# A change to a kernel

A Trainium2 kernel in raw Bass. Each change is traced through the code before it is run; then its result is given, and at the end why.

## The inputs

From the reference program:

~~~python
D_MODEL = 1024
BATCH = 1
SEQ = 256
DEPTH = 2
MIX_WIDTH = D_MODEL
GMLP_WIDTH = MIX_WIDTH // 2
N_GMLP_HEADS = 8
GMLP_HEAD_DIM = GMLP_WIDTH // N_GMLP_HEADS
CHUNK = 128
DIFF_WIDTH = MIX_WIDTH - GMLP_WIDTH
N_DIFF_HEADS = 4
DIFF_V_DIM = DIFF_WIDTH // N_DIFF_HEADS
DIFF_HEAD_DIM = DIFF_V_DIM // 2
BLOCK_Q = 128
IN_WIDTH = 2 * GMLP_WIDTH + 3 * DIFF_WIDTH
D_FF = ((8 * D_MODEL // 3 + 127) // 128) * 128
N_EXPERTS = 8
TOP_K = 2
D_FF_EXPERT = D_FF
N_DENSE = (DEPTH + 1) // 2
N_MOE = DEPTH // 2
N_MOD = 6
EPS = 1e-6
kernel_name = "hybrid_gmlp_diffattn_moe_adaln"
_drawn_inputs = setup_inputs
def setup_inputs(seed: int = 0) -> dict:
    key = jax.random.key(seed)
    ks = jax.random.split(key, 32)
    f32 = jnp.float32
    nrm = lambda k, shape, s: jax.random.normal(k, shape, f32) * s
    D = D_MODEL
    return {
        "x": nrm(ks[0], (BATCH, SEQ, D), 1.0),
        "c": nrm(ks[1], (BATCH, D), 1.0),
        "w_ada": nrm(ks[2], (DEPTH, D, N_MOD * D), 0.5 * D ** -0.5),
        "b_ada": nrm(ks[3], (DEPTH, N_MOD * D), 0.02),
        "norm1_g": 1.0 + nrm(ks[4], (DEPTH, D), 0.02),
        "norm2_g": 1.0 + nrm(ks[5], (DEPTH, D), 0.02),
        "w_in": nrm(ks[6], (DEPTH, D, IN_WIDTH), D ** -0.5),
        "w_out": nrm(ks[7], (DEPTH, MIX_WIDTH, D), MIX_WIDTH ** -0.5),
        "gmlp_vnorm_g": 1.0 + nrm(ks[8], (DEPTH, GMLP_WIDTH), 0.02),
        "gmlp_ws": nrm(ks[9], (DEPTH, N_GMLP_HEADS, CHUNK, CHUNK), CHUNK ** -0.5),
        "gmlp_bs": 1.0 + nrm(ks[10], (DEPTH, N_GMLP_HEADS, CHUNK), 0.1),
        "lam_q1": nrm(ks[11], (DEPTH, DIFF_HEAD_DIM), 0.1),
        "lam_k1": nrm(ks[12], (DEPTH, DIFF_HEAD_DIM), 0.1),
        "lam_q2": nrm(ks[13], (DEPTH, DIFF_HEAD_DIM), 0.1),
        "lam_k2": nrm(ks[14], (DEPTH, DIFF_HEAD_DIM), 0.1),
        "diff_subln_g": 1.0 + nrm(ks[15], (DEPTH, DIFF_V_DIM), 0.02),
        "ffn_w_gate": nrm(ks[16], (N_DENSE, D, D_FF), D ** -0.5),
        "ffn_w_up": nrm(ks[17], (N_DENSE, D, D_FF), D ** -0.5),
        "ffn_w_down": nrm(ks[18], (N_DENSE, D_FF, D), D_FF ** -0.5),
        "w_router": nrm(ks[19], (N_MOE, D, N_EXPERTS), D ** -0.5),
        "moe_w_gate": nrm(ks[20], (N_MOE, N_EXPERTS, D, D_FF_EXPERT), D ** -0.5),
        "moe_w_up": nrm(ks[21], (N_MOE, N_EXPERTS, D, D_FF_EXPERT), D ** -0.5),
        "moe_w_down": nrm(ks[22], (N_MOE, N_EXPERTS, D_FF_EXPERT, D), D_FF_EXPERT ** -0.5),
        "final_g": 1.0 + nrm(ks[23], (D,), 0.02),
    }
def setup_inputs(seed=0):
    import zlib
    import numpy as np
    out = dict(_drawn_inputs(seed))
    spreads = {}
    factors = {'norm1_g': 7.039,
     'norm2_g': 3.762,
     'gmlp_vnorm_g': 8.0,
     'lam_q1': 4.446,
     'lam_k1': 4.929,
     'lam_q2': 6.103,
     'lam_k2': 5.383,
     'diff_subln_g': 25.076,
     'final_g': 8.525}
    for name, (base, spread) in spreads.items():
        noise = np.random.default_rng([zlib.crc32(name.encode()), seed]).standard_normal(out[name].shape)
        drawn = base * np.exp(spread * noise) if base else spread * noise
        out[name] = __import__('jax').numpy.asarray(drawn.astype(out[name].dtype))
    for name, factor in factors.items():
        out[name] = (out[name] * factor).astype(out[name].dtype)
    return out
~~~

## The kernel

This version passes the check below. Parts that the changes do not touch are left out, as marked.

~~~python
import math
from contextlib import ExitStack
import numpy as np
import concourse.bass as bass
from concourse import mybir
from concourse.alu_op_type import AluOpType as ALU
ACT = mybir.ActivationFunctionType
AX = mybir.AxisListType
F32 = mybir.dt.float32
F32R = mybir.dt.float32r
I32 = mybir.dt.int32
U32 = mybir.dt.uint32
P = 128
D = 1024
KT = D // P
SEQ = 256
NT = SEQ // P
# ... lines 18 to 26 left out
NE = 8
FB = 256
NBLK = FF // FB
CB = 512
# ... lines 31 to 38 left out
SPLITS_PER_BLOCK = 6
SLOTS = 96
ROUNDS_MAX = -(-SEQ // SLOTS)
EXPERT_CHUNKS = 3 * NBLK
EXPERT_SPLITS = SPLITS_PER_BLOCK * NBLK
# ... lines 44 to 89 left out
def trunk(nc, t, out):
# ... lines 91 to 101 left out
    S_OUT = [0, 0]
    S_FFN = S_OUT[0] + 4 * (D // CB)
    S_IN[1] = S_FFN + EXPERT_SPLITS
    S_OUT[1] = S_IN[1] + 4 * (INW // CB)
    S_MOE = S_OUT[1] + 4 * (D // CB)
    assert EXPERT_SPLITS % NB_MOE == 0 and NB_MOE == 2 * NB
    def split_in_block(b, q):
        return 0 + q if b == 0 else 4 + (b - 1) * 6 + q
# ... lines 110 to 112 left out
    with ctx:
# ... lines 114 to 200 left out
        gate_of = sb("gate_of", [P, NT, ROUNDS_MAX * NE], offset=o); o += NT * ROUNDS_MAX * NE * 4
# ... lines 202 to 204 left out
        rows_of = sb("rows_of", [P, NT, ROUNDS_MAX * NE + 1, 2], offset=o); o += NT * (ROUNDS_MAX * NE + 1) * 8
# ... lines 206 to 222 left out
        before = sb("before", [P, P], offset=o + FB * 4)
# ... lines 224 to 229 left out
        slot_of = sb("slot_of", [P, NT, ROUNDS_MAX * NE + 1], offset=o); o += 224
# ... lines 231 to 236 left out
        w12 = sb("w12", [P, NT, 2], offset=o); o += 32
        wsum = sb("wsum", [P, NT, 1], offset=o); o += 32
        hit = sb("hit", [P, NT, 2, NE], offset=o); o += NT * 2 * NE * 4
        mask = sb("mask", [P, NT, NE], offset=o); o += 64
        most = sb("most", [P, ROUNDS_MAX], offset=o); o += 32
        rounds_f = sb("rounds_f", [P, ROUNDS_MAX], offset=o); o += 32
# ... lines 243 to 245 left out
        def hi_of(s):
            if s < S_MOE:
                return w_hi[:, s % NB, :]
            b = (s - S_MOE) % NB_MOE
            return more_hi[:, b, :] if b < NB else w_hi[:, (s - NB_MOE) % NB, :]
        def lo_of(s):
            if s < S_MOE:
                return w_lo[:, s % NB, :]
            b = (s - S_MOE) % NB_MOE
# ... lines 255 to 285 left out
        def sum_bank(i):
# ... lines 287 to 289 left out
            if layer == 0 and (layer, j) in BESIDE_IN[layer][:3]:
                return bank[(2 * BESIDE_IN[layer].index((layer, j)) + 1) % 3]
# ... lines 292 to 294 left out
        def sem(name):
            return ctx.enter_context(nc.semaphore(name))
# ... lines 297 to 299 left out
        split_used = sem("split_used")
# ... lines 301 to 333 left out
        g_gelu = sem("g_gelu")
        u_out = sem("u_out")
        ws_mm = sem("ws_mm")
        ws_out = sem("ws_out")
        qk_mm = sem("qk_mm")
        qk_out_a = sem("qk_out_a")
        qk_out_v = sem("qk_out_v")
        vstat_done = sem("vstat_done")
        vstd_done = sem("vstd_done")
        vrstd_done = sem("vrstd_done")
        v_done = sem("v_done")
        vm_mm = sem("vm_mm")
        ua_done = sem("ua_done")
        v_step = sem("v_step")
        v_step2 = sem("v_step2")
        sc_mm = sem("sc_mm")
        negmax = sem("negmax")
        exp_done = sem("exp_done")
        a_done = sem("a_done")
        at_mm = sem("at_mm")
        at_out = sem("at_out")
        o_mm = sem("o_mm")
        o_out = sem("o_out")
        lam_step = sem("lam_step")
        lam_dots = sem("lam_dots")
        lam_exps = sem("lam_exps")
        osq_done = sem("osq_done")
        ostd_done = sem("ostd_done")
        ob_done = sem("ob_done")
        ys_done = sem("ys_done")
        x_step = sem("x_step")
        x_own = sem("x_own")
        out_tile = sem("out_tile")
        down_end = sem("down_end")
        dve_step = sem("dve_step")
        act_step = sem("act_step")
        gu_mm = sem("gu_mm")
        silu_done = sem("silu_done")
        act_done = sem("act_done")
        fT_mm = sem("fT_mm")
        fT_hi_done = sem("fT_hi_done")
        fT_lo_done = sem("fT_lo_done")
        h_sent = sem("h_sent")
        logitT_mm = sem("logitT_mm")
        logitT_out = sem("logitT_out")
        idx_mm = sem("idx_mm")
# ... lines 380 to 385 stand in the diff
        row_now = sem("row_now")
        gather_on = sem("gather_on")
        store_on = sem("store_on")
        yg_in = [sem(f"yg_in{a}") for a in range(NT)]
        y_clear = sem("y_clear")
        first_half = sem("first_half")
        mix_done = sem("mix_done")
        last_pick = sem("last_pick")
        put_mm = sem("put_mm")
        put_done = sem("put_done")
        y_gated = sem("y_gated")
        back_mm = sem("back_mm")
        r_mm = sem("r_mm")
        r_out = sem("r_out")
        logit_mm = sem("logit_mm")
        gap_done = sem("gap_done")
        gexp_done = sem("gexp_done")
        mask_done = sem("mask_done")
        count_mm = sem("count_mm")
        total_mm = sem("total_mm")
        rows_hi_done = sem("rows_hi_done")
        rows_lo_done = sem("rows_lo_done")
        row_no_done = sem("row_no_done")
        pick_mm = sem("pick_mm")
        first_rows = sem("first_rows")
        rounds_done = sem("rounds_done")
        pick_done = sem("pick_done")
        ga_mm = sem("ga_mm")
        ga_hi = sem("ga_hi")
        ga_lo = sem("ga_lo")
        m_sl = sem("m_sl")
        m_ac = sem("m_ac")
        m_tm = sem("m_tm")
        m_th = sem("m_th")
        m_tl = sem("m_tl")
        out_ready = sem("out_ready")
        out_sent = [sem(f"out_sent{a}") for a in range(NT)]
        def kview(ap):
            return ap.rearrange("(k p) n -> p k n", p=P)
        def chunk_source(c):
            kind, layer, j, half = c
            if kind == "ada":
                return kview(t["w_ada"][layer])[:, 4 * half:4 * half + 4, CB * j:CB * j + CB]
            if kind == "in":
                return kview(t["w_in"][layer])[:, 4 * half:4 * half + 4, CB * j:CB * j + CB]
            if kind == "out":
                return kview(t["w_out"][layer])[:, 4 * half:4 * half + 4, CB * j:CB * j + CB]
# ... lines 433 to 485 left out
        def _(sp):
# ... lines 487 to 491 left out
            for n, c in enumerate(STREAM):
                if n >= RING:
# ... lines 494 to 498 left out
                    for past in STREAM[max(n - RING, 0):ahead - RING + 1]:
                        if past[0] == "ada" and (past[1], past[2]) in ADA[:4]:
                            sp.wait_ge(start_read, 2 * ADA.index((past[1], past[2])) + past[3] + 1)
# ... lines 502 to 507 left out
            def load_expert(e, turn):
                for j, (kind, b) in enumerate(EXPERT):
# ... lines 510 to 512 left out
                    sp.wait_ge(split_done, turn * EXPERT_SPLITS + freed(ahead - RING, past))
                    sp.sem_inc(sp_turn, 1)
# ... lines 515 to 521 left out
            n_turns = sp.value_load(rounds[0:1, 0:1], min_val=NE, max_val=ROUNDS_MAX * NE)
# ... lines 523 to 531 left out
        def _(pool):
# ... lines 533 to 554 left out
            def shift_h(i, dst, piece, quarters=(0, 2)):
                for n in quarters:
# ... lines 557 to 559 left out
                    pool.tensor_tensor(dst[:, a, cols], dst[:, a, cols], mod[:, piece, cols], ALU.add).then_inc(h_done, 1)
# ... lines 561 to 568 left out
            def v_squares(layer):
                for a in range(NT):
# ... lines 571 to 573 left out
                    pool.tensor_tensor(vsq[:, a, :], va, va, ALU.mult).then_inc(v_step, 1)
                pool.wait_ge(vgain_in, 16 * (layer + 1))
                pool.wait_ge(a_done, NH * (layer + 1))
                for a in range(NT):
                    pool.wait_ge(v_step, NT * layer + a + 1)
                    va = z[:, a, GW:2 * GW]
                    pool.tensor_tensor(va, va, vgain[:, :], ALU.mult).then_inc(v_step2, 1)
            pool.wait_ge(consts, 6)
            for i, name in enumerate(("lam_q1", "lam_k1", "lam_q2", "lam_k2")):
                broadcast(lam_rows[:, i, :, :], t[name].rearrange("l n -> (l n)"), lam_in)
            load_mixer(0)
            pool.dma_start(w_route[:, :, :], t["w_router"][0].rearrange("(k p) e -> p k e", p=P)).then_inc(route_in, 16)
            shift_h(0, h_tok, SH1)
            load_gain(1)
            load_vgain(0)
            v_squares(0)
            load_gain(2)
            pool.wait_ge(h_scaled, 5)
            load_mixer(1)
            load_gain(3)
            load_vgain(1)
            v_squares(1)
            for a in range(NT):
                for n in (a, 2 + a):
                    wait_quarter(pool, (h_done, h_own), 3, n)
                pool.dma_start(h_rows[P * a:P * a + P, :], m_htok[:, a, :]).then_inc(h_sent, 16)
            pool.memset(raw_before[:, :], 1.0).then_inc(pool_step, 1)
            pool.memset(y_sb[:, :], 0.0).then_inc(pool_step, 1)
            pool.iota(slot_int[:, :], pattern=[[1, P]], base=0, channel_multiplier=0).then_inc(pool_step, 1)
            pool.iota(tok_int[:, 0, :], pattern=[[P, NT]], base=0, channel_multiplier=1).then_inc(pool_step, 1)
            pool.iota(tok_int[:, 1, :], pattern=[[2 * P, NT]], base=-2 * SEQ, channel_multiplier=2).then_inc(pool_step, 1)
            pool.iota(tok_int[:, 2, :], pattern=[[0, NT]], base=2 * SEQ, channel_multiplier=1).then_inc(pool_step, 1)
            pool.wait_ge(pool_step, 11)
            pool.affine_select(out=before[:, :], in_=raw_before[:, :], compare_op=ALU.is_gt, fill=0.0,
                               base=0, pattern=[[1, P]], channel_multiplier=-1).then_inc(consts, 1)
            pool.tensor_copy(slot_no[:, :], slot_int[:, :]).then_inc(consts, 1)
            pool.tensor_copy(tok_row[:, :, :], tok_int[:, :, :]).then_inc(consts, 1)
            load_gain(4)
            def gather_tokens(turn):
                pool.wait_ge(idx_done, turn + 1)
                pool.sem_inc(gather_on, 1)
                pool.indirect_dma_start(out=hg[0:SLOTS, :], out_offset=None, in_=h_rows,
                                        in_offset=bass.IndirectOffsetOnAxis(ap=idx[0:SLOTS, 0:1], axis=0))\
                    .then_inc(hg_in, 16)
            def store_output(turn):
                pool.wait_ge(y_out, turn * 2 + 2)
                pool.wait_ge(row_now, turn + 1)
                pool.sem_inc(store_on, 1)
                pool.indirect_dma_start(out=y_rows, out_offset=bass.IndirectOffsetOnAxis(ap=idx[0:SLOTS, 2:3], axis=0),
                                        in_=y_sb[0:SLOTS, :], in_offset=None).then_inc(y_sent, 16)
            pool.dma_start(y_rows[0:2 * SEQ, :].rearrange("(p r) d -> p r d", r=4),
                           y_sb[:, :].unsqueeze(1).to_broadcast([P, 4, D])).then_inc(y_clear, 16)
            pool.wait_ge(h_sent, 16 * NT)
            pool.wait_ge(y_clear, 16)
# ... lines 628 to 633 stand in the diff
                pool.sem_inc(y_free, 1)
                pool.wait_ge(ga_mm, i * 2 + 2)
                gather_tokens(i + 1)
            store_output(n_last)
# ... lines 638 to 643 stand in the diff
        def _(act):
            steps = [0]
            def then(ins):
                steps[0] += 1
                ins.then_inc(act_step, 1)
                act.wait_ge(act_step, steps[0])
            def split_hi(s, src, like, base=0):
                buffers = NB if s < S_MOE else NB_MOE
                if s >= NB:
                    act.wait_ge(split_used, base + (s - buffers + 1))
                act.activation(like(hi_of(s)), src, ACT.Copy).then_inc(hi_done, 1)
            def flat(ap):
                return ap
            def pairs(ap):
                return ap.rearrange("p (g n) -> p g n", g=2)
            def wait_chunk(kind, n, base=0):
                slot, count = slot_count(kind, n)
                act.wait_ge(chunk_in[slot], base + count)
            def std_of_rows(i, junk):
                for n, (a, half) in enumerate(BY_TILE):
                    if i == 0:
                        act.wait_ge(x_in, 16)
                    else:
                        wait_quarter(act, (x_step, x_own), i - 1, n)
                    cols = slice(CB * half, CB * half + CB)
                    then(act.activation(junk[:, a, cols], x[:, a, cols], ACT.Square, accum_out=ssq[:, half, a:a + 1]))
                    if half == 0:
                        then(act.activation(mean0[:, a:a + 1], ssq[:, 0, a:a + 1], ACT.Identity,
                                            bias=eps_col[:, 0:1], scale=1.0 / D))
                    else:
                        act.activation(std[:, a:a + 1], ssq[:, 1, a:a + 1], ACT.Sqrt, bias=mean0[:, a:a + 1],
                                       scale=1.0 / D).then_inc(std_done, 1)
            def row_square(i, a, half):
                wait_rows(act, (x_step, x_own), i - 1, a, half)
                cols = slice(CB * half, CB * half + CB)
                then(act.activation(junk[:, :], x[:, a, cols], ACT.Square, accum_out=ssq[:, half, a:a + 1]))
                if half == 0:
                    then(act.activation(mean0[:, a:a + 1], ssq[:, 0, a:a + 1], ACT.Identity,
                                        bias=eps_col[:, 0:1], scale=1.0 / D))
                else:
                    act.activation(std[:, a:a + 1], ssq[:, 1, a:a + 1], ACT.Sqrt, bias=mean0[:, a:a + 1],
                                   scale=1.0 / D).then_inc(std_done, 1)
            def router_rows(a, half):
                act.wait_ge(r_mm, 2 * a + half + 1)
                act.activation(r_hT[:, 4 * half:4 * half + 4, P * a:P * a + P],
                               bank[2 * a + half][:, :].rearrange("p (k n) -> p k n", k=4), ACT.Copy).then_inc(r_out, 1)
# ... lines 690 to 744 left out
            def gu_hi(b, q):
# ... lines 746 to 748 left out
                split_hi(S_FFN + split_in_block(b, q), gu_raw(n, q), pairs)
            act.wait_ge(silu_c_done, 1)
            act.activation(silu_b[:, :, :, :], silu_c[:, :].rearrange("p (h k) -> p h k", h=2)[:, :, 0:2]
                           .unsqueeze(3).to_broadcast([P, 2, 2, P]), ACT.Copy).then_inc(silu_b_done, 1)
            act.wait_ge(consts, 5)
            for layer in range(DEPTH):
# ... lines 755 to 774 left out
                def block_done(t):
                    if layer == 0:
                        act.wait_ge(in0_used, 2 * (t + 1))
                    else:
                        act.wait_ge(split_used, S_IN[layer] + 4 * (t + 1))
# ... lines 780 to 912 left out
                if layer == 0:
                    for b in range(NBLK + 1):
# ... lines 915 to 942 left out
                        if b < NBLK:
                            for a in range(NT):
                                if a == 0:
                                    act.wait_ge(gu_mm, b + 1)
                                else:
                                    act.wait_ge(split_used, S_FFN + split_in_block(b, 3) + 1)
# ... lines 949 to 966 left out
            def expert_out(turn):
                act.wait_ge(y_free, turn + 1)
                act.wait_ge(split_used, turn * EXPERT_SPLITS + S_MOE)
                for half in range(2):
                    act.activation(y_sb[0:SLOTS, CB * half:CB * half + CB], bank[half][0:SLOTS, :], ACT.Copy)\
                       .then_inc(y_out, 1)
            then(act.activation(scratch[:, :], eps_col[:, :], ACT.Silu))
            modulation_out()
            def first_hi(i):
                ring = i * (16 * EXPERT_CHUNKS // RING)
                n = N0 + EWHERE[("gate", 0)]
                wait_chunk("gate", n, ring)
                wait_chunk("up", n + 1, ring)
                for q in range(NB):
                    split_hi(S_MOE + split_in_block(0, q), gu_raw(n, q), pairs, i * EXPERT_SPLITS)
            first_hi(0)
            act.wait_ge(pick_mm, 1)
            act.activation(hg[0:SLOTS, 0:CB], bank[2][0:SLOTS, :], ACT.Copy).then_inc(first_rows, 1)
            gathered_hi(0)
            act.wait_ge(rounds_done, 2)
            n_last = act.value_load(rounds[0:1, 1:2], min_val=NE - 1, max_val=ROUNDS_MAX * NE - 1)
            def turn(i, last):
                ring = i * (16 * EXPERT_CHUNKS // RING)
                splits = i * EXPERT_SPLITS
                blocks = i * NBLK
                def silu_of(b):
                    act.wait_ge(split_used, splits + (S_MOE + split_in_block(b, 3) + 1))
                    act.activation(m_silu[0:SLOTS, :], bank[4 + b % 2][0:SLOTS, 0:FB], ACT.Silu).then_inc(m_sl, 1)
                def hidden_hi(b):
                    act.wait_ge(m_tm, blocks + (b + 1))
                    act.activation((mT_hi, mT_hi_end)[b // (NBLK - 1)][:, :], bank[6][:, FB * (b % 2):FB * (b % 2) + 2 * SLOTS], ACT.Copy).then_inc(m_th, 1)
                def down_hi(b, parts=range(2)):
                    n = N0 + EWHERE[("down", b)]
                    wait_chunk("down", n, ring)
                    for c in parts:
                        split_hi(S_MOE + down_split(b, c), down_raw(n, c), flat, splits)
                for b in range(NBLK):
                    n = N0 + EWHERE[("gate", b)]
                    if b:
                        wait_chunk("gate", n, ring)
                        wait_chunk("up", n + 1, ring)
                    for q in range(4):
                        if b or q >= NB:
                            split_hi(S_MOE + split_in_block(b, q), gu_raw(n, q), pairs, splits)
                        if b and q == SILU_AFTER[b]:
                            silu_of(b - 1)
                        if b == 0 and q == 2:
                            expert_out(i)
# ... lines 1015 to 1022 stand in the diff
                            act.activation(y_pairs[a][:, 0, cols], y_pairs[a][:, 0, cols], ACT.Copy,
                                           scale=w12[:, a, 0:1]).then_inc(first_half, 1)
                    if b:
                        down_hi(b - 1)
                        hidden_hi(b - 1)
                silu_of(NBLK - 1)
                down_hi(NBLK - 1, [0])
                hidden_hi(NBLK - 1)
                down_hi(NBLK - 1, [1])
                if last:
                    then(act.activation(scratch[:, :], eps_col[:, :], ACT.Sqrt))
                else:
                    gathered_hi(i + 1)
                    first_hi(i + 1)
            with act.Fori(0, n_last) as i:
                turn(i, False)
            turn(n_last, True)
            std_of_rows(2 * DEPTH, h_tok)
        @blk.vector
        def _(dve):
            steps = [0]
            def then(ins):
                steps[0] += 1
                ins.then_inc(dve_step, 1)
                dve.wait_ge(dve_step, steps[0])
            def split_lo(s, count, src, like, splits=0):
                dve.wait_ge(hi_done, splits + (s + 1))
                dve.tensor_tensor(like(lo_of(s)), src, like(hi_of(s).bitcast(F32)),
                                  ALU.subtract).then_inc(split_done, 1)
            def flat(ap):
                return ap
            def pairs(ap):
                return ap.rearrange("p (g n) -> p g n", g=2)
            ada_no = [0]
            ada_seen = [0]
            def modulation_out(upto_block=None):
                upto_block = ada_no[0] if upto_block is None else upto_block
                for i in range(ada_seen[0], upto_block):
                    layer, j = ADA[i]
                    src = sum_bank(i)
                    if is_scale(i):
                        dve.wait_ge(ada_mm, i + 1)
                        norm_no = 2 * layer + (j // 2 == SC2)
                        if norm_no == 0:
                            dve.wait_ge(gain0_in, 16)
                        else:
                            dve.wait_ge(gain_in, 16 * norm_no)
                        half = j % 2
                        dve.scalar_tensor_tensor(out=mod_block(i), in0=src[:, :], scalar=1.0,
                                                 in1=gain[:, CB * half:CB * half + CB], op0=ALU.add,
                                                 op1=ALU.mult).then_inc(ada_out, 1)
                        dve.wait_ge(ada_out, i + 1)
                        dve.sem_inc(gain_used, 1)
# ... lines 1076 to 1079 left out
            def ada_half(half, tiles=range(4)):
# ... lines 1081 to 1090 left out
                for q in tiles:
                    k = 4 * half + q
                    first = half == 0 and q == start
                    ins = dve.scalar_tensor_tensor(
                        out=acc, in0=raw[:, n % RING, CB * q:CB * q + CB], scalar=silu_c[:, k:k + 1],
                        in1=ada_bias[:, i % 2, :] if first else acc, op0=ALU.mult, op1=ALU.add)
# ... lines 1097 to 1106 left out
            def norm(i, a_piece, b_piece, dst, quarters=range(4)):
                order = BY_HALF if a_piece is not None else BY_TILE
                for n in quarters:
# ... lines 1110 to 1115 left out
                    dve.scalar_tensor_tensor(out=dst[:, a, cols], in0=x[:, a, cols], scalar=rstd[:, a:a + 1],
                                             in1=by, op0=ALU.mult, op1=ALU.mult)\
                       .then_inc(out_ready if a_piece is None else h_scaled, 1)
                    if b_piece is not None and n % 2:
                        dve.wait_ge(h_scaled, 4 * i + n + 1)
                        dve.tensor_tensor(dst[:, a, cols], dst[:, a, cols], mod[:, b_piece, cols], ALU.add).then_inc(h_own, 1)
# ... lines 1122 to 1127 left out
            def row_scaled(i, n, a, half, piece, dst):
                cols = slice(CB * half, CB * half + CB)
                wait_rows(dve, (x_step, x_own), i - 1, a, half)
                dve.tensor_tensor(dst[:, a, cols], x[:, a, cols], mod[:, piece, cols], ALU.mult).then_inc(h_scaled, 1)
            def row_norm(i, n, a, half, piece, dst):
# ... lines 1133 to 1137 left out
                dve.scalar_tensor_tensor(out=dst[:, a, cols], in0=dst[:, a, cols], scalar=rstd[:, a:a + 1],
                                         in1=mod[:, piece, cols], op0=ALU.mult, op1=ALU.add)\
                   .then_inc((h_done, h_own)[a], 1)
            def row_update(stage, order, n, src, piece):
# ... lines 1142 to 1149 left out
                dve.tensor_tensor(ys[:, n % 2, :], src[:, :], mod[:, piece, cols], ALU.mult).then_inc(ys_done, 1)
                dve.wait_ge(ys_done, 4 * stage + n + 1)
                dve.tensor_tensor(x[:, a, cols], x[:, a, cols], ys[:, n % 2, :], ALU.add).then_inc((x_step, x_own)[a], 1)
# ... lines 1153 to 1174 left out
            def gu_lo(b, q):
                n = WHERE[("gate", 0, b, 0)]
                split_lo(S_FFN + split_in_block(b, q), taken(n, q), gu_raw(n, q), pairs)
# ... lines 1178 to 1189 left out
            for layer in range(DEPTH):
# ... lines 1191 to 1193 left out
                def block_done(t):
                    if layer == 0:
                        dve.wait_ge(in0_used, 2 * (t + 1))
                    else:
                        dve.wait_ge(split_used, S_IN[layer] + 4 * (t + 1))
# ... lines 1199 to 1203 left out
                def lambda_dots():
                    dve.wait_ge(lam_in, 64)
                    for i in range(2):
                        then(dve.tensor_tensor(lam_rows[:, 2 * i, :, :], lam_rows[:, 2 * i, :, :],
                                               lam_rows[:, 2 * i + 1, :, :], ALU.mult))
                        dve.tensor_reduce(lam_sum[:, i, :], lam_rows[:, 2 * i, :, :], axis=AX.X, op=ALU.add)\
                           .then_inc(lam_step, 1)
                    dve.wait_ge(lam_step, 2)
                    dve.sem_inc(lam_dots, 1)
                def lambdas():
                    dve.wait_ge(lam_exps, 1)
                    then(dve.tensor_tensor(lam[:, :], lam_exp[:, 0, :], lam_exp[:, 1, :], ALU.subtract))
                    for i in range(DEPTH):
                        then(dve.tensor_scalar(lam[:, i:i + 1], lam[:, i:i + 1], 0.8 - 0.6 * math.exp(-0.3 * i), None, ALU.add))
                def mixer_rows():
                    for g in range(2):
                        dve.wait_ge(ws_mm, 2 * layer + g + 1)
                        dve.tensor_tensor(wsT[:, 4 * g:4 * g + 4, :],
                                          bank[4 + g][:, :].rearrange("p (g n) -> p g n", g=4),
                                          upto[:, :].unsqueeze(1).to_broadcast([P, 4, P]), ALU.mult).then_inc(ws_out, 1)
                    dve.wait_ge(mixer_in, 48 * (layer + 1))
                    lam_init = 0.8 - 0.6 * math.exp(-0.3 * layer)
                    then(dve.tensor_scalar(subln[:, :], subln[:, :], 1.0 - lam_init, None, ALU.mult))
                def gate_sums():
                    for a in range(NT):
                        dve.wait_ge(v_step, NT * layer + a + 1)
                        dve.tensor_reduce(gstat[:, NG * a:NG * a + NG], vsq[:, a, :].rearrange("p (g n) -> p g n", g=NG),
                                          axis=AX.X, op=ALU.add).then_inc(vstat_done, 1)
                def head_max(h):
# ... lines 1233 to 1240 left out
                    dve.tensor_scalar(st[:, 4:8], st[:, 0:4], -DH ** -0.5, None, ALU.mult).then_inc(negmax, 1)
                def head_maps(h):
# ... lines 1243 to 1245 left out
                    then(dve.tensor_tensor(st[:, 14:16], st[:, 14:16], lam[:, layer:layer + 1].to_broadcast([P, 2]), ALU.mult))
                    parts = [slice(0, P), slice(P, 3 * P)]
                    for a in range(NT):
                        ins = dve.tensor_scalar(prob(h, 1, parts[a]), prob(h, 1, parts[a]), st[:, 14 + a:15 + a], None, ALU.mult)
                        if a:
                            then(ins)
                    for a in range(NT):
                        ins = dve.scalar_tensor_tensor(out=prob(h, 0, parts[a]), in0=prob(h, 0, parts[a]),
                                                       scalar=st[:, 12 + a:13 + a], in1=prob(h, 1, parts[a]),
                                                       op0=ALU.mult, op1=ALU.subtract)
# ... lines 1256 to 1320 left out
                def gates_scaled():
                    dve.wait_ge(vrstd_done, layer + 1)
                    for a in range(NT):
                        dve.wait_ge(v_step2, NT * layer + a + 1)
                        vg = z[:, a, GW:2 * GW].rearrange("p (g n) -> p g n", g=NG)
                        dve.tensor_tensor(vg, vg, gstat[:, NG * a:NG * a + NG].unsqueeze(2).to_broadcast([P, NG, GD]),
                                          ALU.mult).then_inc(v_done, 1)
                def heads_scaled(pair):
# ... lines 1329 to 1333 left out
                    for a in range(NT):
                        for h in (2 * pair, 2 * pair + 1):
                            oh = z[:, a, 2 * GW + DV * h:2 * GW + DV * h + DV]
                            dve.scalar_tensor_tensor(out=oh, in0=oh, scalar=gstat[:, 48 + NH * a + h:49 + NH * a + h],
                                                     in1=subln[:, :], op0=ALU.mult, op1=ALU.mult).then_inc(ob_done, 1)
# ... lines 1339 to 1347 left out
                for half in range(2):
                    dve.wait_ge(vm_mm, 2 * layer + half + 1)
                    for g in range(4):
                        gg = 4 * half + g
                        ug = z[:, :, GD * gg:GD * gg + GD]
                        dve.scalar_tensor_tensor(out=ug, in0=bank[6 + half][:, 2 * GD * g:2 * GD * g + 2 * GD].rearrange("p (a n) -> p a n", a=NT),
                                                 scalar=bsT[:, gg:gg + 1], in1=ug, op0=ALU.add, op1=ALU.mult).then_inc(ua_done, 1)
# ... lines 1355 to 1359 left out
                def out_update(order, n):
                    a, half = order[n]
                    if half == 0:
                        dve.wait_ge(split_used, S_OUT[layer] + 6)
                    elif a == 0:
                        dve.wait_ge(out_tile, layer + 1)
                    else:
                        dve.wait_ge(split_used, S_OUT[layer] + 8)
# ... lines 1368 to 1375 left out
                if layer == 0:
# ... lines 1377 to 1397 left out
                    for b in range(NBLK + 1):
# ... lines 1399 to 1425 left out
                        if b < NBLK:
                            for a in range(NT):
                                dve.wait_ge(silu_done, NT * b + a + 1)
                                dve.tensor_tensor(f_act[:, a, :], f_silu[:, a, :], bank[4 + a][:, FB:2 * FB],
                                                  ALU.mult).then_inc(act_done, 1)
# ... lines 1431 to 1434 left out
                    def down_update(n):
                        if n < 3:
                            dve.wait_ge(down_end, n + 1)
                        else:
                            dve.wait_ge(split_used, S_FFN + EXPERT_SPLITS)
# ... lines 1440 to 1483 left out
            then(dve.tensor_tensor(hit[:, :, :, :], slot_no[:, 0:NE].unsqueeze(1).unsqueeze(1).to_broadcast([P, NT, 2, NE]),
                                   top_f[:, :, 0:2].unsqueeze(3).to_broadcast([P, NT, 2, NE]), ALU.is_equal))
            dve.tensor_tensor(mask[:, :, :], hit[:, :, 0, :], hit[:, :, 1, :], ALU.add).then_inc(mask_done, 1)
            dve.wait_ge(gexp_done, 1)
            then(dve.tensor_scalar(wsum[:, :, :], e2[:, :, :], 1.0, None, ALU.add))
            then(dve.reciprocal(w12[:, :, 0:1], wsum[:, :, :]))
            then(dve.tensor_tensor(w12[:, :, 1:2], e2[:, :, :], w12[:, :, 0:1], ALU.mult))
            then(dve.memset(rows_of[:, :, ROUNDS_MAX * NE, :], 0.0))
            then(dve.tensor_copy(rows_of[:, :, 0:ROUNDS_MAX * NE, 0],
                                 tok_row[:, 0, :].unsqueeze(2).to_broadcast([P, NT, ROUNDS_MAX * NE])))
            for again in range(ROUNDS_MAX):
                then(dve.tensor_tensor(rows_of[:, :, NE * again:NE * again + NE, 1], hit[:, :, 1, :],
                                       tok_row[:, 1, :].unsqueeze(2).to_broadcast([P, NT, NE]), ALU.add))
            dve.tensor_copy(idx[:, 2:3], tok_row[:, 2, 0:1]).then_inc(row_now, 1)
            dve.wait_ge(mask_done, 1)
            then(dve.memset(slot_of[:, :, ROUNDS_MAX * NE:ROUNDS_MAX * NE + 1], -1.0))
            dve.wait_ge(count_mm, 1)
            then(dve.scalar_tensor_tensor(out=slot_of[:, :, 0:NE],
                                          in0=bank[4][:, 32:32 + NT * NE].rearrange("p (a e) -> p a e", a=NT),
                                          scalar=1.0, in1=mask[:, :, :], op0=ALU.add, op1=ALU.mult))
            then(dve.tensor_scalar(slot_of[:, :, 0:NE], slot_of[:, :, 0:NE], -1.0, None, ALU.add))
# ... lines 1505 to 1508 left out
            def make_idx(turn):
# ... lines 1510 to 1516 left out
                dve.tensor_scalar(idx[0:SLOTS, 1:2], bank[7][0:SLOTS, 1:2], tok_row[0:SLOTS, 2, 0:1], None, ALU.add)\
# ... lines 1518 to 1525 left out
            for again in range(1, ROUNDS_MAX):
                then(dve.tensor_scalar(slot_of[:, :, NE * again:NE * again + NE], slot_of[:, :, 0:NE],
                                       -1.0 * SLOTS * again, None, ALU.add))
            dve.tensor_tensor(rows_of[:, :, 0:ROUNDS_MAX * NE, 1], rows_of[:, :, 0:ROUNDS_MAX * NE, 1],
                              slot_of[:, :, 0:ROUNDS_MAX * NE], ALU.subtract).then_inc(row_no_done, 1)
            dve.wait_ge(total_mm, 1)
            then(dve.reduce_max(most[:, 0:1], bank[5][:, 64:64 + NE], AX.X))
            for again in range(1, ROUNDS_MAX):
                then(dve.tensor_scalar(rounds_f[:, again:again + 1], most[:, 0:1], float(SLOTS * again), float(NE),
                                       ALU.is_gt, ALU.mult))
            then(dve.tensor_tensor(rounds_f[:, 0:1], rounds_f[:, 1:2], rounds_f[:, 2:3], ALU.add))
            dve.tensor_scalar(rounds[:, 0:1], rounds_f[:, 0:1], float(NE), None, ALU.add).then_inc(rounds_done, 1)
            dve.tensor_scalar(rounds[:, 1:2], rounds_f[:, 0:1], float(NE - 1), None, ALU.add).then_inc(rounds_done, 1)
            def first_lo(i, parts=range(NB)):
                n = N0 + EWHERE[("gate", 0)]
                for q in parts:
                    split_lo(S_MOE + split_in_block(0, q), taken(n, q), gu_raw(n, q), pairs, i * EXPERT_SPLITS)
            dve.wait_ge(pick_mm, 2)
            dve.tensor_copy(hg[0:SLOTS, CB:2 * CB], bank[3][0:SLOTS, :]).then_inc(first_rows, 1)
            first_lo(0, [0])
            make_idx(0)
            dve.wait_ge(ada_out, len(ADA))
            dve.wait_ge(rounds_done, 2)
            n_last = dve.value_load(rounds[0:1, 1:2], min_val=NE - 1, max_val=ROUNDS_MAX * NE - 1)
            gathered_lo(0)
            first_lo(0, [1, 2])
            def turn(i, last):
                splits = i * EXPERT_SPLITS
                blocks = i * NBLK
                def gated(b):
                    dve.wait_ge(m_sl, blocks + (b + 1))
                    dve.tensor_tensor(m_act[0:SLOTS, :], m_silu[0:SLOTS, :], bank[4 + b % 2][0:SLOTS, FB:2 * FB], ALU.mult)\
                       .then_inc(m_ac, 1)
                def hidden_lo(b):
                    end = b // (NBLK - 1)
                    dve.wait_ge(m_th, blocks + (b + 1))
                    dve.tensor_tensor((mT_lo, mT_lo_end)[end][:, :], bank[6][:, FB * (b % 2):FB * (b % 2) + 2 * SLOTS],
                                      (mT_hi, mT_hi_end)[end][:, :].bitcast(F32), ALU.subtract).then_inc(m_tl, 1)
                def down_lo(b, parts=range(2)):
                    n = N0 + EWHERE[("down", b)]
                    for c in parts:
                        split_lo(S_MOE + down_split(b, c), taken(n, c), down_raw(n, c), flat, splits)
                for b in range(NBLK):
                    n = N0 + EWHERE[("gate", b)]
                    for q in range(4):
                        if b or q >= NB:
                            split_lo(S_MOE + split_in_block(b, q), taken(n, q), gu_raw(n, q), pairs, splits)
                        if b and q == SILU_AFTER[b]:
                            gated(b - 1)
                        if b == 0 and q == 3 and not last:
                            make_pick(bass.ds(i + 1, 1))
                        if b == 1 and q == 1 and last:
# ... lines 1578 to 1585 stand in the diff
                gated(NBLK - 1)
                down_lo(NBLK - 1, [0])
                hidden_lo(NBLK - 1)
                down_lo(NBLK - 1, [1])
                if not last:
# ... lines 1591 to 1602 stand in the diff
            def mix_quarter(n):
                a, half = BY_TILE[n]
                cols = slice(CB * half, CB * half + CB)
                both = y_pairs[a][:, 0, cols]
                xs = x[:, a, cols]
                dve.wait_ge(first_half, n + 1)
                dve.scalar_tensor_tensor(out=both, in0=y_pairs[a][:, 1, cols], scalar=w12[:, a, 1:2], in1=both,
                                         op0=ALU.mult, op1=ALU.add).then_inc(mix_done, 1)
                dve.wait_ge(mix_done, 3 * n + 1)
                dve.tensor_tensor(both, both, mod[:, G2, cols], ALU.mult).then_inc(mix_done, 1)
                dve.wait_ge(mix_done, 3 * n + 2)
                dve.tensor_tensor(xs, xs, both, ALU.add).then_inc(mix_done, 1)
            with dve.Fori(0, n_last) as i:
                turn(i, False)
            turn(n_last, True)
            dve.wait_ge(y_sent, n_last * 16 + 16)
            dve.wait_ge(split_used, n_last * EXPERT_SPLITS + (EXPERT_SPLITS + S_MOE))
            for half in range(2):
                cols = slice(CB * half, CB * half + CB)
                dve.tensor_tensor(y_sb[0:SLOTS, cols], bank[half][0:SLOTS, :], mod[0:SLOTS, G2, cols], ALU.mult)\
                   .then_inc(y_gated, 1)
            dve.wait_ge(mix_done, 12)
            for n, (a, half) in enumerate(BY_TILE):
                xs = x[:, a, CB * half:CB * half + CB]
                dve.wait_ge(back_mm, n + 1)
                dve.tensor_tensor(xs, xs, bank[2 + n][:, :], ALU.add).then_inc((x_step, x_own)[n % 2], 1)
            dve.wait_ge(gain_in, 16 * 4)
            norm(4, None, None, h_tok)
        @blk.tensor
        def _(pe):
            def three(dst, a_hi, a_lo, b_hi, b_lo, first, last):
                pe.matmul(dst, a_hi, b_hi, start=first, stop=False)
                pe.matmul(dst, a_lo, b_hi, start=False, stop=False)
                return pe.matmul(dst, a_hi, b_lo, start=False, stop=last)
            def hi_then_lo(products, lo_sem, lo_count):
                for dst, a_hi, a_lo, b_hi, b_lo, first, last in products:
                    pe.matmul(dst, a_hi, b_hi, start=first, stop=False)
                    pe.matmul(dst, a_hi, b_lo, start=False, stop=False)
                pe.wait_ge(lo_sem, lo_count)
                for dst, a_hi, a_lo, b_hi, b_lo, first, last in products:
                    done = pe.matmul(dst, a_lo, b_hi, start=False, stop=last)
                return done
            ada_no = [4]
            def ada_first(i, half):
                dst = bank[7 - i % 2][:, :]
                if half == 0 and i >= 2:
# ... lines 1649 to 1666 left out
            def keep_warm(n, b=7):
                for _ in range(n):
                    pe.matmul(bank[b][:, :].rearrange("p (g n) -> p g n", g=4), ones_r[:, :],
                              ones_r[:, :].unsqueeze(1).to_broadcast([P, 4, P]), start=True, stop=True)
# ... lines 1671 to 1700 left out
            for layer in range(DEPTH):
# ... lines 1702 to 1781 left out
                if layer:
# ... lines 1783 to 1789 left out
                    split_piece(0, 0, 0, 1, 3).then_inc(split_used, 1)
                    split_piece(1, 0, 1, 1).then_inc(split_used, 1)
                    split_piece(2, 0, 2, 1, 4).then_inc(split_used, 1)
                for piece in range(20):
# ... lines 1794 to 1854 left out
                    elif piece > 2:
# ... lines 1856 to 1861 left out
                        last.then_inc(split_used, 1)
# ... lines 1863 to 1865 left out
                def out_piece(piece, tiles=range(NT), rows=None):
# ... lines 1867 to 1886 left out
                    if tiles[-1] == NT - 1:
                        last.then_inc(split_used, 1)
# ... lines 1889 to 1922 left out
                if layer == 0:
                    def gu_piece(b, q, a, rows=None):
                        s = S_FFN + split_in_block(b, q)
# ... lines 1926 to 1947 left out
                    gu_piece(0, 0, 1, 3).then_inc(split_used, 1)
                    gu_piece(0, 1, 1).then_inc(split_used, 1)
                    gu_piece(0, 2, 1, 4).then_inc(split_used, 1)
# ... lines 1951 to 1957 left out
                    for b in range(NBLK + 1):
                        for q in range(4):
                            if q == 3 and b and BESIDE_FFN[b - 1] and BESIDE_FFN[b - 1] not in SUM_AFTER_FFN:
                                ada_sum()
                            if b < NBLK and (b or q > 2):
# ... lines 1963 to 1968 left out
                                last.then_inc(split_used, 1)
                            if q == 1 and 0 < b < NBLK:
                                hidden_turned(b - 1)
                        if b:
# ... lines 1973 to 1982 left out
                            if b < NBLK:
                                for c in range(2):
# ... lines 1985 to 1987 left out
                                    last.then_inc(split_used, 1)
                                    if b == NBLK - 1 and c == 0:
                                        hidden_turned(b)
                            else:
# ... lines 1992 to 1994 left out
                                down_piece(0, 1, 1).then_inc(split_used, 1)
                                down_piece(1, 1, 1).then_inc(split_used, 1)
# ... lines 1997 to 2060 left out
            n_last = pe.value_load(rounds[0:1, 1:2], min_val=NE - 1, max_val=ROUNDS_MAX * NE - 1)
            def turn(i, final):
                splits = i * EXPERT_SPLITS
# ... lines 2064 to 2071 left out
                for b in range(NBLK + 1):
                    for q in range(4):
                        if b < NBLK:
                            s = S_MOE + split_in_block(b, q)
# ... lines 2076 to 2089 left out
                            last.then_inc(split_used, 1)
# ... lines 2091 to 2103 left out
                    if b:
                        pe.wait_ge(m_th, blocks + b)
                        for c in range(2):
                            s = S_MOE + down_split(b - 1, c)
# ... lines 2108 to 2121 left out
                            last.then_inc(split_used, 1)
                            if b == NBLK - 1 and c == 0:
                                hidden_turned(b)
            with pe.Fori(0, n_last) as i:
                turn(i, False)
            turn(n_last, True)
# ... lines 2128 to 2149 left out
~~~

## The check

Each version is built for the chip and then run in the instruction-level simulator with its race detector on. The run must end, and the outputs must be finite and agree with the reference within bounds. A version can fail by a data race, a semaphore race, a deadlock, NaN or inf, wrong values, a read of memory that it has not written, or a refusal by the build. The simulator fills memory that was never written with NaN and refuses most reads of bytes that still belong to an earlier tile.

## Change 1, to the kernel above

~~~diff
--- before.py
+++ after.py
@@ -380,6 +380,7 @@
         idx_done = sem("idx_done")
         hg_in = sem("hg_in")
         y_out = sem("y_out")
+        gates_made = sem("gates_made")
         y_sent = sem("y_sent")
         y_free = sem("y_free")
         row_next = sem("row_next")
@@ -628,6 +629,15 @@
             pool.sem_inc(y_free, 1)
             pool.wait_ge(rounds_done, 2)
             n_last = pool.value_load(rounds[0:1, 1:2], min_val=NE - 1, max_val=ROUNDS_MAX * NE - 1)
+            pool.tensor_tensor(gate_of[:, :, 0:NE], hit[:, :, 0, :], w12[:, :, 0:1].to_broadcast([P, NT, NE]), ALU.mult)\
+                .then_inc(gates_made, 1)
+            pool.tensor_tensor(hit[:, :, 1, :], hit[:, :, 1, :], w12[:, :, 1:2].to_broadcast([P, NT, NE]), ALU.mult)\
+                .then_inc(gates_made, 1)
+            pool.wait_ge(gates_made, 2)
+            pool.tensor_tensor(gate_of[:, :, 0:NE], gate_of[:, :, 0:NE], hit[:, :, 1, :], ALU.add).then_inc(gates_made, 1)
+            pool.wait_ge(gates_made, 3)
+            for again in range(1, ROUNDS_MAX):
+                pool.tensor_copy(gate_of[:, :, NE * again:NE * again + NE], gate_of[:, :, 0:NE]).then_inc(gates_made, 1)
             with pool.Fori(0, n_last) as i:
                 store_output(i)
                 pool.wait_ge(y_sent, i * 16 + 16)
@@ -638,6 +648,8 @@
             pool.wait_ge(y_sent, n_last * 16 + 16)
             pool.sem_inc(y_free, 1)
             for a in range(NT):
+                pool.wait_ge(split_used, n_last * EXPERT_SPLITS + (S_MOE + split_in_block((3, 6)[a], 3) + 1))
+                pool.sem_inc(store_on, 1)
                 pool.dma_start(y_pairs[a][:, :, :], y_rows[2 * P * a:2 * P * a + 2 * P, :].rearrange("(p c) d -> p c d", c=2))\
                     .then_inc(yg_in[a], 16)
         @blk.scalar
@@ -1015,8 +1027,8 @@
                     if last and b == 4:
                         act.wait_ge(put_mm, 1)
                         act.activation(put[0:SLOTS, :], bank[7][0:SLOTS, 0:NT * P], ACT.Copy).then_inc(put_done, 1)
-                    if last and b in (5, 6):
-                        a = b - 5
+                    if last and b in (5, 8):
+                        a = b // 3 - 1
                         act.wait_ge(yg_in[a], 16)
                         for half in range(2):
                             cols = slice(CB * half, CB * half + CB)
@@ -1578,8 +1590,8 @@
                             weighted_pick(i)
                         if b == 3 and q == 0 and not last:
                             make_idx(i + 1)
-                        if last and b in (6, 7, 8, 9) and q == 2:
-                            mix_quarter(b - 6)
+                        if last and b in (6, 7, 9, 10) and q == 2:
+                            mix_quarter((6, 7, 9, 10).index(b))
                     if b:
                         down_lo(b - 1)
                         hidden_lo(b - 1)
@@ -1591,12 +1603,7 @@
                     gathered_lo(i + 1)
                     first_lo(i + 1)
             def weighted_pick(i):
-                for a in range(NT):
-                    then(dve.tensor_scalar(gate_of[:, a, 0:NE], hit[:, a, 0, :], w12[:, a, 0:1], None, ALU.mult))
-                    then(dve.scalar_tensor_tensor(out=gate_of[:, a, 0:NE], in0=hit[:, a, 1, :], scalar=w12[:, a, 1:2],
-                                                  in1=gate_of[:, a, 0:NE], op0=ALU.mult, op1=ALU.add))
-                for again in range(1, ROUNDS_MAX):
-                    then(dve.tensor_copy(gate_of[:, :, NE * again:NE * again + NE], gate_of[:, :, 0:NE]))
+                dve.wait_ge(gates_made, 3 + ROUNDS_MAX - 1)
                 for a in range(NT):
                     dve.tensor_scalar(pick_last[:, a, :], slot_no[:, 0:SLOTS], slot_of[:, a, bass.ds(i, 1)],
                                       gate_of[:, a, bass.ds(i, 1)], ALU.is_equal, ALU.mult).then_inc(last_pick, 1)
~~~

### Trace

1. The hunks, in order.
 - Hunk 1 declares semaphore `gates_made`.
 - Hunk 2 adds three Pool `tensor_tensor` ops and `ROUNDS_MAX - 1` copies after `n_last` is loaded, over `gate_of`, `hit` and `w12`.
 - Hunk 3 puts a wait on `split_used` and a `sem_inc(store_on, 1)` before each of the two `y_pairs[a]` loads.
 - Hunk 4 moves ACT's halves for tile 1 from b = 6 to b = 8.
 - Hunk 5 moves DVE's `mix_quarter` calls from b = 6, 7, 8, 9 to 6, 7, 9, 10.
 - Hunk 6 replaces DVE's computation of `gate_of` with `dve.wait_ge(gates_made, 3 + ROUNDS_MAX - 1)`.

2. Constants. ROUNDS_MAX = -(-256 // 96) = 3. The width of the feed-forward part is ((8192 // 3 + 127) // 128) * 128 = 2816, so with FB = 256 NBLK is 11 and b runs 0..10 in a turn of ACT and DVE. EXPERT_SPLITS = 66.

3. Who writes the inputs of the new Pool ops? `hit` and `w12` are written by DVE under `then(...)`, which waits for each completion before DVE goes on. DVE later issues the two `rounds_done` increments. Pool runs its new ops after `pool.wait_ge(rounds_done, 2)`, so both inputs have landed. Reading is ordered.

4. Pool also overwrites `hit[:, :, 1, :]`. Could a DVE read of it still be open? The readers are the `mask` add, covered by `dve.wait_ge(mask_done, 1)`, and the three `rows_of` adds, each under `then`. All precede `rounds_done`. The only other printed reader was the old body of `weighted_pick`, which is gone. ACT and `mix_quarter` use `w12`, which Pool only reads. No open access remains on the printed lines.

5. Order inside Pool. The Trainium skill's GPSIMD page says consecutive Pool instructions are no barrier between cores, so dependent ones deserve a wait. Op 1 writes `gate_of[:, :, 0:8]`; op 2 writes `hit` half 1 in place; they are disjoint. The wait at 2 needs both. Op 3 reads both results and makes 3; a wait at 3 follows. The copies write columns 8:16 and 16:24 and both read 0:8, so they overlap nothing they write. They make 4 and 5.

6. Shapes and legality. `w12[:, :, 0:1]` is [P, 2, 1], broadcast to [P, 2, 8]; `hit[:, :, 0, :]` is [P, 2, 8]; `gate_of` is [P, 2, 24] and its slice is [P, 2, 8]. All are SBUF, so the ban on Pool touching PSUM is not met. Multiply, add and copy are already used on Pool in this kernel.

7. DVE waits for 3 + 3 - 1 = 5, the full total of `gates_made`. All five increments come from Pool before its Fori loop, once per run, and the wait at 5 cannot be met by a subset. `weighted_pick` is called only with `last`, so the constant is not in a loop. `bass.ds(i, 1)` indexes a column up to 23, and all 24 are written.

8. Values. Before: hit0 * w1, then hit1 * w2 + that. Now hit0 * w1, hit1 * w2, then their sum. The hits are 0 or 1 and each token's two experts differ, so the result is the same.

9. Does the earlier write of `gate_of` fall on bytes still in use? It used to be written in the last turn and now before turn 0. Its neighbour `rows_of` in the same offset run is written still earlier by DVE. Lines 202 to 204 and the start of that offset run are left out, so any alias is not visible; nothing printed shows one.

10. The removed `then` calls. `slot_of` was finished under earlier `then` calls and the chain to `row_no_done`. `steps` is a Python count that simply stops growing there, and later `then` numbers stay consistent. No printed line of another engine waits on `dve_step`.

11. Hunk 3 counts. `split_in_block(3, 3)` = 4 + 12 + 3 = 19, wait offset S_MOE + 20. `split_in_block(6, 3)` = 4 + 30 + 3 = 37, offset S_MOE + 38. Both lie inside the last turn's 66. All printed increments of `split_used` are PE's, one per split in order, so a wait value names one point.

12. Can load 0 form a cycle? Pool waits for PE's block 3, q = 3. PE needs the ACT and DVE splits of block 3 and the down splits before them. ACT reaches `act.wait_ge(yg_in[0], 16)` after the q loop of b = 5 (the diff's indentation puts it outside that loop), when block 3's splits and `hidden_hi(1)`, `hidden_hi(2)` are issued. DVE first waits for `first_half` at b = 6, q = 2, after all its block 5 splits. ACT's wait in b = 4 on `put_mm` needs `weighted_pick`, which needs only Pool's pre-loop work. No cycle.

13. Load 1: Pool waits for PE's block 6, q = 3. ACT's wait on `yg_in[1]` comes after the q loop of b = 8, with blocks up to 8 and `hidden_hi(6)` issued. DVE between: n = 0 at b = 6 needs `first_half` 1, n = 1 at b = 7 needs 2, both from ACT's b = 5. At b = 8 DVE has no mix, so it can feed all of block 8. n = 2 at b = 9 and n = 3 at b = 10 need 3 and 4, from ACT's b = 8, whose buffer waits need DVE splits only up to block 8. This closes too.

14. The index maps. b // 3 - 1 gives 0 for 5 and 1 for 8. `(6, 7, 9, 10).index(b)` gives 0..3, and b = 10 exists with NBLK = 11. `mix_done` reaches 12 as the tail demands.

15. Data of the loads. Before them `y_sent` at n_last * 16 + 16 still stands, so every store into `y_rows` has landed. Delaying a read into `y_pairs` moves it further from any earlier user, and the first consumers wait on `yg_in[a]`. The last turn's output bypasses `y_rows`.

16. The extra `store_on` increments follow `store_output(n_last)`. No waiter on it is printed; Pool is its only printed incrementer, and it only grows. Register arithmetic in the new wait matches the form DVE uses with its own `n_last`; Pool has loaded its own.

17. Weighing. The riskiest new access is Pool's in-place write of `hit[:, :, 1, :]`, closed by `pool.wait_ge(rounds_done, 2)` behind DVE's `then` chain. The next is a deadlock through the later `y_pairs` loads, which steps 12 and 13 close. The remaining doubt is an unseen overlap of `gate_of`. The forecast is that the version passes.

Verdict before the run: it passes the check (chance of passing: 87 in 100).

### Result

The version passed the check.

## Why change 1 passed

A near version deadlocked:

~~~text
DeadlockException: Deadlock detected!
simulate(): machine quiescent with 8 timeline(s) still parked — deadlock:
  The program has branches, so an instruction said to be still to come may never run.
  Core 0: DVE is stuck at I-4755 (EventSemaphore, just before kernel.py:1635): mix_done (Sem207) is 9 and must be >= 12. Everything found on this core that adds to it has run; DVE I-4717 (TensorTensor, kernel.py:1621) is the last in program order.
  Core 0: SP is stuck at I-859 (DMACopy, kernel.py:529): out_ready (Sem236) is 0 and must be >= 2. DVE I-4767 (TensorScalarPtr, kernel.py:1128) would add 1, but comes 7 instructions after I-4755, where DVE is stuck; 3 more instructions would add to it.
[cut]
~~~

From that version to this one:

~~~diff
--- before.py
+++ after.py
@@ -649,5 +649,5 @@
             pool.sem_inc(y_free, 1)
             for a in range(NT):
-                pool.wait_ge(split_used, n_last * EXPERT_SPLITS + (S_MOE + split_in_block((4, 7)[a], 3) + 1))
+                pool.wait_ge(split_used, n_last * EXPERT_SPLITS + (S_MOE + split_in_block((3, 6)[a], 3) + 1))
                 pool.sem_inc(store_on, 1)
                 pool.dma_start(y_pairs[a][:, :, :], y_rows[2 * P * a:2 * P * a + 2 * P, :].rearrange("(p c) d -> p c d", c=2))\
@@ -1028,6 +1028,6 @@
                         act.wait_ge(put_mm, 1)
                         act.activation(put[0:SLOTS, :], bank[7][0:SLOTS, 0:NT * P], ACT.Copy).then_inc(put_done, 1)
-                    if last and b in (6, 9):
-                        a = b // 3 - 2
+                    if last and b in (5, 8):
+                        a = b // 3 - 1
                         act.wait_ge(yg_in[a], 16)
                         for half in range(2):
@@ -1591,6 +1591,6 @@
                         if b == 3 and q == 0 and not last:
                             make_idx(i + 1)
-                        if last and b in (7, 8, 10, 11) and q == 2:
-                            mix_quarter((7, 8, 10, 11).index(b))
+                        if last and b in (6, 7, 9, 10) and q == 2:
+                            mix_quarter((6, 7, 9, 10).index(b))
                     if b:
                         down_lo(b - 1)
~~~

The tightest spot is the end of DVE's block loop. `for b in range(NBLK)` with NBLK = 2816 / 256 = 11 emits b = 0 to 10. The condition `if last and b in (6, 7, 9, 10) and q == 2:` meets all four values, so `mix_quarter` is emitted for n = 0, 1, 2 and 3. Each call makes three `mix_done` increments, 12 in all, and `dve.wait_ge(mix_done, 12)` is met.

The near version used `(7, 8, 10, 11)`. The value 11 lies outside the range, so `mix_quarter(3)` was never emitted. Three calls give 9, exactly the message: `mix_done (Sem207) is 9 and must be >= 12`, everything that adds to it has run, and I-4717 is the last in program order. SP's wait on `out_ready` sits behind DVE's stop. The rule comes from the code: a Python membership test on a loop variable drops values outside the range without an error.

The two other moved places agree with the schedule. ACT's halves come at b = 5 and 8, before the DVE quarters that wait on `first_half` at 6 and 9. Pool's loads wait for PE's last-turn splits 19 and 37, `split_in_block` of (3, 3) and (6, 3), and on the printed lines ACT has issued its own splits for them before it stops on `yg_in[a]`.

The trace in hindsight. The forecast was right. Step 14 decided it: "b = 10 exists with NBLK = 11. `mix_done` reaches 12". Steps 12 and 13 close the possible cycles through the moved loads and halves. Steps 9 and 16 rested partly on left-out lines: the bytes that may share `gate_of`'s place, and any waiter on `store_on`. The pass shows that neither failed in this simulated run. It settles nothing about the chip, where the version was not run. Step 17 names the in-place write of `hit` as the riskiest access, while the near version broke in the block numbers of the mix; step 14 had already closed that place.

To carry over. When work is moved to later trips of an unrolled loop by a membership test on its index, check each listed value against the loop's range, then recount the increments against the wait that needs their total.
